# A change to a kernel

A Trainium2 kernel in raw Bass. Each change is traced through the code before it is run; then its result is given, and at the end why.

## The inputs

From the reference program:

~~~python
D_MODEL = 1024
BATCH = 1
SEQ = 256
DEPTH = 2
DEC_BATCH = 8
DEC_SEQ = 8
PAST_LEN = 1024
PAGE_SIZE = 128
D_MIX = D_MODEL
D_A = D_MIX // 2
H_A = 4
DV_A = D_A // H_A
DQK_A = DV_A // 2
D_B = D_MIX - D_A
H_B = 4
DK_B = D_B // H_B
DV_B = D_B // H_B
CONV_W = 4
CHUNK = 64
Q_BLOCK = 128
D_FF = 2816
N_EXPERTS = 8
TOP_K = 2
D_FF_E = 2816
ALPHA = (2 * DEPTH) ** 0.25
BETA_INIT = (8 * DEPTH) ** -0.25
LN_EPS = 1e-5
N_DENSE = (DEPTH + 1) // 2
N_MOE = DEPTH // 2
A_Q = 2 * H_A * DQK_A
A_K = 2 * H_A * DQK_A
A_V = H_A * DV_A
B_QKV = 3 * D_B
B_BETA = H_B
B_DECAY = H_B
B_GATE = D_B
D_IN = A_Q + A_K + A_V + B_QKV + B_BETA + B_DECAY + B_GATE
SPLIT_IDX = (A_Q, A_Q + A_K, A_Q + A_K + A_V, A_Q + A_K + A_V + B_QKV,
             A_Q + A_K + A_V + B_QKV + B_BETA, A_Q + A_K + A_V + B_QKV + B_BETA + B_DECAY)
kernel_name = 'hymba_diffattn_gdn_deepnorm_adaln_step'
~~~

The reference program's inputs, by name, type and shape:

~~~text
x_prompt: float32 [1, 256, 1024]
x_sample: float32 [8, 8, 1024]
cache_k: float32 [2, 80, 128, 4, 128]
cache_v: float32 [2, 80, 128, 4, 128]
state_conv: float32 [2, 8, 3, 1536]
state_delta: float32 [2, 8, 4, 128, 128]
page_table: int32 [8, 8]
c_prompt: float32 [1, 1024]
c_sample: float32 [8, 1024]
w_in: float32 [2, 1024, 3592]
w_out: float32 [2, 1024, 1024]
lam_params: float32 [2, 4, 64]
subln_a: float32 [2, 128]
conv_w: float32 [2, 4, 1536]
a_log: float32 [2, 4]
dt_bias: float32 [2, 4]
norm_b: float32 [2, 128]
ada_w: float32 [2, 1024, 6144]
ada_b: float32 [2, 6144]
ln1_g: float32 [2, 1024]
ln1_b: float32 [2, 1024]
ln2_g: float32 [2, 1024]
ln2_b: float32 [2, 1024]
dense_w_up: float32 [1, 1024, 5632]
dense_w_down: float32 [1, 2816, 1024]
moe_router: float32 [1, 1024, 8]
moe_router_b: float32 [1, 8]
moe_w_up: float32 [1, 8, 1024, 5632]
moe_w_down: float32 [1, 8, 2816, 1024]
~~~

## The kernel

This version passes the check below. Parts that the changes do not touch are left out, as marked.

~~~python
from contextlib import ExitStack
import math
import numpy as np
import concourse.bass as bass
from concourse import mybir
ALU = mybir.AluOpType
ACT = mybir.ActivationFunctionType
AX = mybir.AxisListType
F32 = mybir.dt.float32
I32 = mybir.dt.int32
P = 128
D = 1024
KT = D // P
# ... lines 14 to 17 left out
NTOK = SEQ + NS
DEPTH = 2
H = 4
DQK = 64
PAST = 1024
# ... lines 23 to 31 left out
ALPHA = (2 * DEPTH) ** 0.25
LN_EPS = 1e-5
NEG = -1e30
LAM_INIT = [0.8 - 0.6 * math.exp(-0.3 * l) for l in range(DEPTH)]
SLOPE = [2.0 ** (-8.0 * (h + 1) / H) for h in range(H)]
LEVELS = [1, 2, 4, 8, 16, 32, 64]
# ... lines 38 to 54 stand in the diff
C_ROW = C_LOW + 64
C_IOTA = C_ROW + 3
C_GRP = C_IOTA + NTOK
C_PAIR = C_GRP + 9
C_KQ = C_PAIR + 64
C_QV = C_KQ + 64
NC = C_QV + 8
# ... lines 62 to 79 left out
def constant_tables():
# ... lines 81 to 104 left out
    for qt in range(2):
        q, k = qt * P + np.arange(P)[:, None], np.arange(SEQ)[None, :]
        dp[:, qt] = np.where(q >= k, k - q, NEG)
    ds = (np.arange(PAST)[None, :] - (PAST + rt[:, None])).astype(np.float32)
# ... lines 109 to 118 left out
        self.eng, self.sem, self.n, self.extra, self.start = eng, sem, 0, 0, 0
# ... lines 120 to 128 left out
def trunk_kernel(nc, x_p, x_s, cache_k, cache_v, st_conv, st_delta, ptab, c_p, c_s, w_in, w_out, lam_p,
# ... lines 130 to 132 left out
    with ExitStack() as ctx:
        def sb(name, shape, dt=F32):
            return ctx.enter_context(nc.sbuf_tensor(name, shape, dt))
        def sem(name):
            return ctx.enter_context(nc.semaphore(name))
        ps = ctx.enter_context(nc.psum_tensor("ps", [P, 8, 512], F32))
# ... lines 139 to 151 left out
        mod = sb("mod", [P, DEPTH, 48, 9])
# ... lines 153 to 158 left out
        va = piece(3 * 512).rearrange("p (a n) -> p a n", a=3)
        vrow = piece(4 * P).rearrange("p (a n) -> p a n", a=4)
# ... lines 161 to 165 left out
        kst = piece(3 * 512).rearrange("p (a n) -> p a n", a=3)
        vecT = sb("vecT", [P, 3, P])
        siluC = sb("siluC", [P, KT, 32])
        C = sb("C", [P, NC])
# ... lines 170 to 201 left out
        oA = cut(H * NTOK).rearrange("p (h t) -> p h t", h=H)
        ptr = ptb[:, 0:4, :].rearrange("p a n -> p (a n)").rearrange("p (a n) -> p a n", a=2)
# ... lines 204 to 208 left out
        Gb_e1, bbs1, QK1, XT1, qd1, kd1 = [g4() for _ in range(6)]
# ... lines 210 to 217 left out
        hrow = cut(3 * D).rearrange("p (a n) -> p a n", a=3)
        frow = cut(3 * D).rearrange("p (a n) -> p a n", a=3)
        XE = cut(KT * XN).rearrange("p (k t) -> p k t", k=KT)
        Sel, SelG = [cut(3 * XN).rearrange("p (a t) -> p a t", a=3) for _ in range(2)]
        GT = cut(3 * NTOK).rearrange("p (a t) -> p a t", a=3)
        silB = hT
        at[0] = 0
# ... lines 225 to 230 stand in the diff
            return t.rearrange("p (h t) -> p h t", h=H)[:, :, 0:a]
        s_tab = sem("tables_loaded")
        s_pt = sem("page_table_loaded")
        s_ones = sem("ones_written")
        s_full = [sem(f"chunk_loaded_{i}") for i in range(RING)]
        s_chunk = sem("chunk_done")
        s_vecT = sem("vectors_transposed")
        s_vec = sem("vectors_copied")
        s_xt = sem("x_transposed")
        s_silc = sem("silu_c")
# ... lines 241 to 247 stand in the diff
        s_sq = sem("ln_squared")
        s_var = sem("ln_var")
# ... lines 250 to 281 left out
        s_pO = sem("p_out")
# ... lines 283 to 372 left out
        block = ctx.enter_context(nc.Block())
        def full(pos, e=0):
# ... lines 375 to 380 stand in the diff
        def moe_slot(p, nk, W):
            return ring[:, (POS_MLP[1] + p) % RING, 0:nk * W].rearrange("p (k n) -> p k n", n=W)
        def moe_done(p, i):
            return s_chunk, POS_MLP[1] + p + 1 + i * PAIR_POS
# ... lines 385 to 394 left out
        def classes(eng, i):
            return [eng.value_load(cls[0:1, bass.ds(i + PAIRS * x, 1)], min_val=0, max_val=2) for x in range(2)]
        def wsrc(w, col):
            return w[:, bass.ds(col, CH)].rearrange("(k p) n -> p k n", p=P)
        N_TAB = [0]
        def tables(sp):
            def ld(dst, src):
                N_TAB[0] += 16
                sp.dma_start(dst, src).then_inc(s_tab, 16)
# ... lines 404 to 417 left out
            for l in range(DEPTH):
                ld(wba[:, l * KT:(l + 1) * KT, :], w_in[l][:, 3072:3080].rearrange("(k p) n -> p k n", p=P))
                ld(lamb[:, l, :], lam_p[l:l + 1].rearrange("o a b -> o (a b)").to_broadcast([P, 256]))
                ld(adt[:, 0, l, :], a_log[l:l + 1, :].to_broadcast([P, H]))
                ld(adt[:, 1, l, :], dt_bias[l:l + 1, :].to_broadcast([P, H]))
            ld(wr[:, 0:KT, :], m_r[0].rearrange("(k p) n -> p k n", p=P))
            ld(brb[:], m_rb[0:1, :].to_broadcast([P, NE]))
        N_TABLES = 16 * 26
        @block.sync
        def _(sp):
            tables(sp)
            assert N_TAB[0] == N_TABLES, N_TAB[0]
            sp.dma_start(pt_sb[:], ptab.rearrange("(o a) b -> o (a b)", o=1)).then_inc(s_pt, 16)
            def load(dst, src, pos, e=0, first=False):
# ... lines 432 to 444 stand in the diff
                        p = pos + 2 * j + part
                        load(chunk(p), wsrc(w_up, part * FF + CH * j), p, e)
                for d in range(4):
                    for n, (f0, nf) in enumerate(DN_ROWS):
                        p = pos + 2 * UP + 3 * d + n
                        load(chunk(p)[:, 0:nf, :],
                             w_dn[f0 * P:(f0 + nf) * P, CH * d:CH * (d + 1)].rearrange("(k p) n -> p k n", p=P), p, e)
                for p in range(pos + MLP_CH, pos + MLP_POS):
                    sp.wait_ge(s_chunk, p - RING + 1 + e * MLP_POS)
                    sp.sem_inc(full(p)[0], 16)
            for l in range(DEPTH):
                if l > 0:
                    sp.wait_ge(s_chunk, POS_VO[l - 1] + N_VO)
                sp.dma_start(rowb[0:24, :], st_conv[l].rearrange("s r n -> (s r) n")).then_inc(s_hist, 16)
                for c in range(N_WIN):
# ... lines 460 to 467 stand in the diff
                    sp.wait_ge(s_mB, 3 * l)
                    sp.wait_ge(s_out, 16 * 8 * l)
                def v_pages(s):
                    for p in range(NPG):
                        pg = sp.value_load(pt_sb[0:1, bass.ds(s * NPG + p, 1)], min_val=0, max_val=NPOOL - 1)
                        if l or not isinstance(s, int):
                            sp.wait_ge(s_vd, 64 * l + s * NPG + p - 7)
                        sp.dma_start(vring[:, p, :], cache_v[l, bass.ds(pg, 1)].rearrange("o k h d -> (o k) (h d)")
                                     ).then_inc(s_vf[p], 16)
                v_pages(0)
                with sp.Fori(1, NSEQ) as s:
# ... lines 479 to 481 left out
                else:
                    sp.wait_ge(s_route, 1)
                    with sp.Fori(0, PAIRS) as i:
# ... lines 485 to 487 left out
                        def slot(p, dst, src):
                            sp.wait_ge(s_chunk, POS_MLP[1] + p - RING + 1 + i * PAIR_POS)
                            sp.dma_start(dst, src.rearrange("(k p) n -> p k n", p=P)).then_inc(moe_full(p, i)[0], 16)
# ... lines 491 to 503 left out
        def _(pool):
            link = Chain(pool, s_cp)
            nc.gpsimd.memset(onesm[:], 1.0).then_inc(s_ones, 1)
            nc.gpsimd.memset(mean1[:], 1.0 / D).then_inc(s_ones, 1)
# ... lines 508 to 512 left out
            nc.gpsimd.memset(siluC[:], 0.0).then_inc(s_ones, 1)
            nc.gpsimd.memset(wba[:, DEPTH * KT:, :], 0.0).then_inc(s_ones, 1)
# ... lines 515 to 554 left out
        def _(pe):
            mm, tr = nc.tensor.matmul, nc.tensor.transpose
            def ln(n):
                for k in range(KT):
                    pe.wait_ge(s_lnin, KT * n + k + 1)
                    m = mm(ps[:, 0, 0:NTOK], mean1[:], xT[:, k, :], start=(k == 0), stop=(k == KT - 1))
                m.then_inc(s_mean, 1)
                for k in range(KT):
                    if k % 2 == 0:
                        pe.wait_ge(s_sq, 4 * n + k // 2 + 1)
                    m = mm(ps[:, 1, 0:NTOK], mean1[:], sq[:, k, :], start=(k == 0), stop=(k == KT - 1))
                m.then_inc(s_var, 1)
            def take(pos, e=0):
                pe.wait_ge(*full(pos, e))
                return chunk(pos)
# ... lines 570 to 589 left out
            def up(pos, e, nff, rhs, n):
                for j in range(UP):
# ... lines 592 to 595 left out
                    two_tiles(w, b, rhs, n).then_inc(s_chunk, 1)
                    w = take(pos + 2 * j + 1, e)
                    two_tiles(w, b + 2, rhs, n).then_inc(s_chunk, 1)
                pe.wait_ge(s_ff, nff + UP)
            def dense():
                up(POS_MLP[0], 0, 0, hT, NTOK)
                for d in range(4):
                    for i, (f0, nf) in enumerate(DN_ROWS):
# ... lines 604 to 608 left out
                        m.then_inc(s_chunk, 1 + (MLP_POS - MLP_CH if d == 3 and i == 2 else 0))
# ... lines 610 to 620 left out
            def big_slot(ci, j, i, h):
# ... lines 622 to 640 left out
                if len(halves) == 1:
                    m.then_inc(s_chunk, 1)
                elif h == 1:
                    m.then_inc(s_chunk, 2)
                elif q == 1:
                    m.then_inc(s_bh, 1)
            def small_slot(ci, cj, j, i):
# ... lines 648 to 672 left out
                if len(BIG[ci][0]) == 1:
                    m.then_inc(s_chunk, 1)
            def turn_small(cj, c, i):
                M, G = SMALL[cj]
                bank = 6 + c % 2
# ... lines 678 to 690 left out
            def down_big(ci, d, i):
# ... lines 692 to 699 left out
                m.then_inc(s_chunk, 1)
            def down_small(cj, d, i):
# ... lines 702 to 718 left out
                m.then_inc(s_chunk, 1)
# ... lines 720 to 769 left out
            for b, n in enumerate((100, 96, 64, 72)):
                m = tr(ps[:, 0, b * P:b * P + n], vrow[0:n, b, :], ident[0:n, 0:n])
            m.then_inc(s_vecT, 1)
            for k in range(KT):
                if k >= 4:
                    pe.wait_ge(s_lnin, k - 3)
                for t, (c0, nt) in enumerate(TILES):
# ... lines 777 to 809 stand in the diff
                    m = tr(ps[:, 7, 24 * f:24 * f + 24], rowb[0:24, f * P:(f + 1) * P], ident[0:24, 0:24])
                m.then_inc(s_histT, 1)
                for c in range(N_WIN):
                    w = take(POS_WIN[l] + c)
                    if c == 3:
                        pe.wait_ge(s_histc, l + 1)
                    if c >= 4:
                        pe.wait_ge(s_pev, N_WIN * l + c - 3)
                    two_tiles(w, 2 * (c % 4), hT).then_inc(s_chunk, 1)
                pe.wait_ge(s_pev, N_WIN * (l + 1))
                narrow(wba[:, l * KT:, :], 6)
                for c in range(2):
                    w = take(POS_VO[l] + c)
                    for t, (c0, nt) in enumerate(TILES):
                        for k in range(KT):
                            m = mm(ps[0:nt, 3 * c + t, 0:CH], hT[:, k, c0:c0 + nt], w[:, k, :],
                                   start=(k == 0), stop=(k == KT - 1))
                    m.then_inc(s_chunk, 1)
# ... lines 828 to 834 left out
                pe.wait_ge(s_pev, N_WIN * (l + 1))
# ... lines 836 to 849 left out
                units = [(h, qt) for h in range(H) for qt in range(2)]
                def scores(u):
                    h, qt = units[u]
                    nk = P * (qt + 1)
# ... lines 854 to 859 left out
                    for m_ in range(2):
                        r = slice(64 * m_, 64 * m_ + 64)
                        m = mm(ps[:, 2 * (u % 2) + m_, 0:nk], pA[r, h, qt * P:(qt + 1) * P],
                               pA[r, 4 + h, 0:nk], start=True, stop=True)
                    m.then_inc(s_pS, 1)
                scores(0)
# ... lines 866 to 871 stand in the diff
                    for kb in range(qt + 1):
# ... lines 873 to 885 stand in the diff
                    def turn(n):
                        pe.wait_ge(s_kf[n % 4], 16 * (4 * g + n // 4 + 1))
# ... lines 888 to 953 left out
                def prepare(T):
                    c0, nt = TILES[T]
# ... lines 956 to 1006 left out
                def outputs(T):
                    c0, nt = TILES[T]
# ... lines 1009 to 1073 left out
                levels((2,))
                pe.wait_ge(s_g2c, 17 * l + 17)
                outputs(2)
# ... lines 1077 to 1083 stand in the diff
                h_ready(2 * l + 1)
                if l == 0:
                    dense()
                else:
                    narrow(wr, 7)
                    narrow_rows(DEPTH, 6).then_inc(s_rt, 1)
                    for t, (c0, nt) in enumerate(TILES):
                        for k in range(KT):
                            m = tr(ps[0:nt, 2 * t + k // 4, (k % 4) * P:(k % 4 + 1) * P], hT[:, k, c0:c0 + nt], ident)
                    m.then_inc(s_hrT, 1)
                    pe.wait_ge(s_sel, 1)
                    for t, (c0, nt) in enumerate(TILES):
# ... lines 1096 to 1106 left out
                ln(4 * l + 3)
            pe.wait_ge(s_lnin, KT * 8 + KT)
            for t, (c0, nt) in enumerate(TILES):
                for k in range(KT):
                    m = tr(ps[0:nt, 2 * t + k // 4, (k % 4) * P:(k % 4 + 1) * P], xT[:, k, c0:c0 + nt], ident)
                m.then_inc(s_yT, 1)
        @block.scalar
        def _(act):
            A = nc.scalar.activation
            link = Chain(act, s_ca)
            def ln_stats(n):
                for p in range(4):
                    act.wait_ge(s_xc, 4 * n + p + 1)
                    A(sq[:, 2 * p:2 * p + 2, :], xc[:, 2 * p:2 * p + 2, :], ACT.Square).then_inc(s_sq, 1)
                act.wait_ge(s_var, n + 1)
# ... lines 1122 to 1128 stand in the diff
                      bias=mod[:, l, 24 * half + k, 0:1]).then_inc(s_h, 1)
            def ln_post(n, l, half):
                ln_stats(n)
                for k in range(KT):
                    act.wait_ge(s_xn, 4 * n + k // 2 + 1)
                    c = 32 * half + 8 * l + k
                    A(xT[:, k, :], xc[:, k, :], ACT.Identity, scale=vecT[:, 2, c:c + 1],
                      bias=vecT[:, 2, c + 16:c + 17]).then_inc(s_lnin, 1)
# ... lines 1137 to 1142 left out
            cps = ps[:, 0, 3 * P:3 * P + 72]
            A(vecT[:, 0, 0:100], ps[:, 0, 0:100], ACT.Copy).then_inc(s_vec, 1)
            A(vecT[:, 1, 0:96], ps[:, 0, P:P + 96], ACT.Copy).then_inc(s_vec, 1)
# ... lines 1146 to 1163 stand in the diff
                ln_mod(4 * l, l, 0)
                act.wait_ge(s_histT, l + 1)
                A(pBs[:, :, :, 0:3], ps[:, 7, 0:288].rearrange("p (f s r) -> p f s r", f=12, r=3), ACT.Copy).then_inc(s_histc, 1)
# ... lines 1167 to 1169 left out
                for c in range(N_WIN):
                    act.wait_ge(s_chunk, POS_WIN[l] + c + 1)
                    b = 2 * (c % 4)
                    if c < 4:
                        A(pA[:, 2 * c:2 * c + 2, :], ps[:, b:b + 2, 0:NTOK], ACT.Copy,
                          scale=DQK ** -0.5 if c < 2 else 1.0).then_inc(s_pev, 1)
                    elif c < 10:
                        f = 2 * (c - 4)
                        A(pB[:, f:f + 2, 3:3 + SEQ], ps[:, b:b + 2, 0:SEQ], ACT.Copy)
                        link(A(pBs[:, f:f + 2, :, 3:11], ps[:, b:b + 2, SEQ:NTOK].rearrange("p a (s r) -> p a s r", r=8), ACT.Copy))
# ... lines 1180 to 1206 left out
                for u in range(8):
                    h, qt = u // 2, u % 2
                    nk = P * (qt + 1)
                    act.wait_ge(s_pM, 8 * l + u + 1)
                    for m_ in range(2):
                        m = A(scb[:, u % 2, 512 * m_:512 * m_ + nk], scb[:, u % 2, 512 * m_:512 * m_ + nk], ACT.Exp,
                              bias=small[:, 100 + 4 * (u % 2) + m_:101 + 4 * (u % 2) + m_],
                              accum_out=small[:, 102 + 4 * (u % 2) + m_:103 + 4 * (u % 2) + m_])
# ... lines 1215 to 1226 stand in the diff
                        act.wait_ge(s_sS, NPAIR * l + i)
                    for a in range(2):
                        for m_ in range(2):
                            r = slice(64 * m_, 64 * m_ + 64)
                            m = A(qbd[r, a, :, 16 * a + 8 * m_:16 * a + 8 * m_ + 8],
                                  pA[r, 0:H, bass.ds(SEQ + a * DSEQ + i * (2 * DSEQ), DSEQ)], ACT.Copy)
                    m.then_inc(s_qb, 1)
                def pair_k(i, ns):
                    g = NPAIR * l + i
                    for n in ns:
                        act.wait_ge(s_kt, 16 * g + n + 1)
                        if not (l == 0 and isinstance(i, int) and i == 0 and n < 2):
                            act.wait_ge(s_kmm, 16 * g + n - 1)
                        A(ktb[:, n % 2, :], ps[:, n % 2, :], ACT.Copy).then_inc(s_ktA, 1)
# ... lines 1241 to 1243 left out
                def pair_out(i):
# ... lines 1245 to 1248 left out
                    A(ptb[:, 0:4, :], ps[:, 5, :].rearrange("p (a n) -> p a n", a=4), ACT.Copy).then_inc(s_sTc, 1)
                    for a in range(2):
                        act.wait_ge(s_sV, 2 * g + a + 1)
                        A(ob[:, a, :], ps[:, 7 - 2 * a, 0:P], ACT.Copy).then_inc(s_ob, 1)
                    act.wait_ge(s_oT, g + 1)
                    A(oA[:, :, bass.ds(SEQ + i * (2 * DSEQ), 2 * DSEQ)].rearrange("p h (a t) -> p h a t", a=2),
                      ps[:, 6, 0:64].rearrange("p (a h t) -> p h a t", a=2, h=H), ACT.Copy).then_inc(s_sO, 1)
# ... lines 1256 to 1270 left out
                for h in range(H + 1):
                    if h < H:
                        if h >= 2:
                            act.wait_ge(s_os, H * l + h - 1)
                        A(ctmp[:, h % 2, :], oA[:, h, :], ACT.Square).then_inc(s_oq, 1)
# ... lines 1276 to 1281 left out
                def prepare(T):
                    c0, nt = TILES[T]
# ... lines 1284 to 1296 left out
                def levels(tiles):
                    nt = TILES[tiles[0]][1]
                    for v in range(3 if tiles[0] == 2 else 7):
                        for x, T in enumerate(tiles):
                            i0 = 17 * l + (14 if T == 2 else 0) + len(tiles) * v + x
                            act.wait_ge(s_g1, i0 + 1)
                            A(c3(PREP[T][10], nt)[0:nt], c3(ps[0:nt, LEVEL_BANKS[T][0], :], nt), ACT.Copy).then_inc(s_g1c, 1)
                def outputs(T):
                    c0, nt = TILES[T]
                    n = 3 * l + T
                    smp = T == 2
                    if smp:
                        act.wait_ge(s_kqS, l + 1)
                        act.wait_ge(s_g2c, 17 * l + 17)
                        A(Rsb, ps[:, 1:3, :].rearrange("p b n -> p (b n)"), ACT.Copy).then_inc(s_kqc, 1)
# ... lines 1312 to 1316 left out
                    A(rr[0:nt, :], ps[0:nt, 2, :], ACT.Copy).then_inc(s_gr, 1)
                    act.wait_ge(s_gV, n + 1)
                    A(vn[0:nt, :], ps[0:nt, 3, :], ACT.Copy).then_inc(s_gv, 1)
# ... lines 1320 to 1340 left out
                def silu(pos, e, n0, n, first):
                    for j in range(UP):
                        act.wait_ge(s_chunk, pos + 2 * j + 1 + e * MLP_POS)
# ... lines 1344 to 1346 left out
                def pack(ci, cj, i):
                    N = places(ci, cj)[3]
                    for k in range(KT):
                        act.wait_ge(s_xeT, KT * i + k + 1)
                        A(XE[:, k, 0:N], ps[:, k, 0:N], ACT.Copy).then_inc(s_xe, 1)
# ... lines 1352 to 1375 left out
                def turn_small(cj, c, i):
                    M, G = SMALL[cj]
                    bank = 6 + c % 2
# ... lines 1379 to 1390 left out
                def gate_rows(ci, cj, i):
                    act.wait_ge(*moe_done(DN_POS + 22, i))
                    A(frow[:, 0, :].rearrange("p (b n) -> p b n", b=2), ps[:, 0:2, :], ACT.Copy).then_inc(s_fr, 1)
# ... lines 1394 to 1396 left out
                    for r, nr in enumerate(blocks):
                        act.wait_ge(s_gtT, 6 * i + per * (r + 1))
                        A(GT[0:nr, r, :], ps[0:nr, banks[r], 0:NTOK], ACT.Copy).then_inc(s_gt, per)
# ... lines 1400 to 1412 left out
                else:
                    act.wait_ge(s_out, 16 * 8 * DEPTH)
                    act.wait_ge(s_hrT, 1)
                    for t, (c0, nt) in enumerate(TILES):
                        A(hrow[0:nt, t, :].rearrange("p (a n) -> p a n", a=2), ps[0:nt, 2 * t:2 * t + 2, :], ACT.Copy).then_inc(s_hr, 1)
# ... lines 1418 to 1423 left out
            for t, (c0, nt) in enumerate(TILES):
                act.wait_ge(s_yT, t + 1)
                A(yrow[0:nt, t, :].rearrange("p (a n) -> p a n", a=2), ps[0:nt, 2 * t:2 * t + 2, :], ACT.Copy).then_inc(s_y, 1)
        @block.vector
        def _(dve):
            V = nc.vector
            link = Chain(dve, s_cd)
            def ln(n):
                dve.wait_ge(s_mean, n + 1)
                for p in range(4):
                    V.tensor_tensor(xc[:, 2 * p:2 * p + 2, :], xT[:, 2 * p:2 * p + 2, :],
                                    ps[:, 0:1, 0:NTOK].to_broadcast([P, 2, NTOK]), ALU.subtract).then_inc(s_xc, 1)
                dve.wait_ge(s_rstd, n + 1)
                for p in range(4):
                    V.tensor_tensor(xc[:, 2 * p:2 * p + 2, :], xc[:, 2 * p:2 * p + 2, :],
                                    rstd[:, 0:1, :].to_broadcast([P, 2, NTOK]), ALU.mult).then_inc(s_xn, 1)
            def seqs(t):
                return t.rearrange("p k (s r) -> p k s r", r=DSEQ)
            def per_seq(l, f0, nf):
# ... lines 1443 to 1455 stand in the diff
                t = seqs(ctmp[:, :, 0:NS])
                dve.wait_ge(s_lnin, KT * (4 * l + 2 * half + 1) + k0)
                link(V.tensor_tensor(t, seqs(src[:, :, SEQ:NTOK]), per_seq(l, g0, 2), ALU.mult))
                V.tensor_tensor(xT[:, k0:k0 + 2, SEQ:], xT[:, k0:k0 + 2, SEQ:], ctmp[:, :, 0:NS], ALU.add).then_inc(s_lnin, 2)
            for k in range(KT):
# ... lines 1461 to 1478 stand in the diff
                    m = V.tensor_reduce(lamw[:, a:a + 1], ctmp[:, 0, 0:64], AX.X, ALU.add)
                    if a == 0:
# ... lines 1481 to 1484 left out
                link(V.tensor_scalar(lamc[:, l, 0:1], lamw[:, 4:5], -LAM_INIT[l], None, ALU.add))
                link(V.scalar_tensor_tensor(out=lamc[:, l, 1:2], in0=C[:, C_ROW + 2:C_ROW + 3], scalar=lamc[:, l, 0:1],
# ... lines 1487 to 1493 stand in the diff
                for f in range(12):
                    dve.wait_ge(s_pev, N_WIN * l + 5 + f // 2)
# ... lines 1496 to 1500 left out
                    wc = lambda i: vecT[:, 1, 48 * l + 12 * i + f:48 * l + 12 * i + f + 1]
                    V.tensor_scalar(out_p, pB[:, f, 0:SEQ], wc(0), None, ALU.mult)
                    link(V.tensor_scalar(out_s, smp[:, :, 0:DSEQ], wc(0), None, ALU.mult))
                    for i in range(1, CW):
                        m = V.scalar_tensor_tensor(out=out_p, in0=pB[:, f, i:i + SEQ], scalar=wc(i), in1=out_p, op0=ALU.mult, op1=ALU.add)
                        m = V.scalar_tensor_tensor(out=out_s, in0=smp[:, :, i:i + DSEQ], scalar=wc(i), in1=out_s, op0=ALU.mult, op1=ALU.add)
# ... lines 1507 to 1522 left out
                for c in range(2):
                    dve.wait_ge(s_chunk, POS_VO[l] + c + 1)
# ... lines 1525 to 1533 left out
                V.tensor_copy(kst[0:NS, 2, :], ps[0:NS, 2, :]).then_inc(s_kst, 1)
# ... lines 1535 to 1547 left out
                def p_max(uu):
                    h, qt = uu // 2, uu % 2
                    nk = P * (qt + 1)
                    dve.wait_ge(s_pS, 8 * l + uu + 1)
                    if uu >= 2:
                        dve.wait_ge(s_pT, 8 * l + uu - 1)
                    for m_ in range(2):
                        m = V.scalar_tensor_tensor(out=scb[:, uu % 2, 512 * m_:512 * m_ + nk], in0=dP[:, qt, 0:nk], scalar=SLOPE[h],
                                                   in1=ps[:, 2 * (uu % 2) + m_, 0:nk], op0=ALU.mult, op1=ALU.add)
                    link(m)
                    V.tensor_reduce(small[:, 100 + 4 * (uu % 2):102 + 4 * (uu % 2)],
                                    scb[:, uu % 2, 0:1024].rearrange("p (a n) -> p a n", a=2)[:, :, 0:nk],
                                    AX.X, ALU.max, negate=True).then_inc(s_pM, 1)
                def p_probs(uu):
                    nk = P * (uu % 2 + 1)
                    b = 102 + 4 * (uu % 2)
                    dve.wait_ge(s_pE, 8 * l + uu + 1)
                    link(V.reciprocal(small[:, b:b + 2], small[:, b:b + 2]))
                    link(V.tensor_scalar(small[:, b + 1:b + 2], small[:, b + 1:b + 2], lamc[:, l, 0:1], None, ALU.mult))
                    p1, p2 = scb[:, uu % 2, 0:nk], scb[:, uu % 2, 512:512 + nk]
                    link(V.tensor_scalar(p1, p1, small[:, b:b + 1], None, ALU.mult))
                    V.scalar_tensor_tensor(out=p1, in0=p2, scalar=small[:, b + 1:b + 2], in1=p1, op0=ALU.mult, op1=ALU.add).then_inc(s_pA, 1)
                p_max(0)
# ... lines 1571 to 1577 stand in the diff
                    if l or not (isinstance(i, int) and i == 0):
                        dve.wait_ge(s_sT, g)
                    V.scalar_tensor_tensor(out=scb[:, 0, 0:PAST], in0=dS[:], scalar=C[:, C_ROW:C_ROW + 1],
                                           in1=ps[:, 2:4, :].rearrange("p a n -> p (a n)"), op0=ALU.mult, op1=ALU.add)
                    link(V.scalar_tensor_tensor(out=scb[:, 0, PAST:PAST + NS], in0=dN[:, bass.ds(i, 1), :].rearrange("p o n -> p (o n)"),
                                                scalar=C[:, C_ROW:C_ROW + 1], in1=ps[:, 4, 0:NS], op0=ALU.mult, op1=ALU.add))
# ... lines 1584 to 1588 left out
                    if l or not (isinstance(i, int) and i == 0):
# ... lines 1590 to 1611 left out
                def prepare(T):
                    c0, nt = TILES[T]
# ... lines 1614 to 1650 left out
                def right_side(T):
                    c0, nt = TILES[T]
# ... lines 1653 to 1670 left out
                def sample_states():
# ... lines 1672 to 1684 left out
                    V.tensor_tensor(c3(oG, nt), c3(ps[:, 4, :], nt), c3(qd, nt), ALU.add).then_inc(s_goa, 1)
# ... lines 1686 to 1693 left out
                def mix(T):
                    c0, nt = TILES[T]
# ... lines 1696 to 1698 left out
                    V.scalar_tensor_tensor(out=mixT[:, 4:8, c0:c0 + nt], in0=c3(oG, nt), scalar=vecT[:, 0, 98 + l:99 + l],
                                           in1=pA[:, 8:12, c0:c0 + nt], op0=ALU.mult, op1=ALU.mult).then_inc(s_mB, 1)
# ... lines 1701 to 1716 left out
                    m = V.tensor_copy(kqp[:, h, 0:NSEQ, 8:16], c3(qd, NS)[:, h, :].rearrange("p (s t) -> p s t", t=DSEQ))
                m.then_inc(s_kq, 1)
                right_side(2)
# ... lines 1720 to 1726 stand in the diff
                ln(4 * l + 1)
                ln_mod(4 * l + 2, l, 1)
                dve.wait_ge(s_xa, 2 * l + 2)
                def swiglu(pos, e, n0, n, js):
                    for j in js:
                        dve.wait_ge(s_sil, n0 + j + 1)
                        dve.wait_ge(s_chunk, pos + 2 * j + 2 + e * MLP_POS)
                        b = 4 * (j % 2) + 2
                        V.tensor_tensor(ff[:, 2 * j:2 * j + 2, 0:n], sil[:, j % 2, :, 0:n], ps[:, b:b + 2, 0:n], ALU.mult).then_inc(s_ff, 1)
                def select(ci, cj, eb, es, table, what):
                    so, N = places(ci, cj)[2:4]
                    for t in range(3):
                        for e, c0, c1 in ((eb, 0, so), (es, so, N)):
                            col = lambda w: route[:, w, t, bass.ds(e, 1)]
                            m = V.tensor_scalar(table[:, t, c0:c1], C[:, C_IOTA:C_IOTA + c1 - c0], col(2), col(what), ALU.is_equal, ALU.mult)
# ... lines 1742 to 1795 left out
                def pair(i, final=False):
# ... lines 1797 to 1801 left out
                    for k in range(KT):
                        dve.wait_ge(s_cb, KT * i + k + 1)
                        dve.wait_ge(s_fa, KT * (i + 1))
                        V.tensor_tensor(mixT[:, k, :], mixT[:, k, :], ps[:, k, 0:NTOK], ALU.add).then_inc(s_fa, 1)
                if l == 0:
                    swiglu(POS_MLP[0], 0, 0, NTOK, range(UP))
                    for d in range(4):
                        dve.wait_ge(s_chunk, POS_MLP[0] + 2 * UP + 3 * d + 3)
                        residual(ps[:, 2 * d:2 * d + 2, :], 2 * d, l, 1)
                else:
                    dve.wait_ge(s_nar, DEPTH + 1)
# ... lines 1813 to 1859 left out
                    V.tensor_scalar(order[:], small[:, 16:24], -1.0, None, ALU.add).then_inc(s_route, 1)
# ... lines 1861 to 1866 left out
                    V.tensor_tensor(cls[:], small[:, 32:40], small[:, 40:48], ALU.add).then_inc(s_route, 1)
                    dve.wait_ge(s_out, 16 * 8 * DEPTH)
# ... lines 1869 to 1903 left out
~~~

## The check

Each version is built for the chip and then run in the instruction-level simulator with its race detector on. The run must end, and the outputs must be finite and agree with the reference within bounds. A version can fail by a data race, a semaphore race, a deadlock, NaN or inf, wrong values, a read of memory that it has not written, or a refusal by the build. The simulator fills memory that was never written with NaN and refuses most reads of bytes that still belong to an earlier tile.

## Change 1, to the kernel above

~~~diff
--- before.py
+++ after.py
@@ -38,17 +38,20 @@
 TILES = [(0, 128), (128, 128), (256, 64)]
 RING = 6
 CH = 256
-ADA_CH = 6 * D // CH
+ADA_EARLY = 2 * D // CH
+ADA_LATE = 4 * D // CH
 WIN_COLS = [0, 256, 512, 768] + [1536 + 256 * j for j in range(6)] + [3080, 3336]
 N_WIN = len(WIN_COLS)
-N_VO = 6
+N_VO = 6 + ADA_LATE
 UP = FF // CH
 DN_ROWS = [(0, 8), (8, 8), (16, 6)]
 MLP_CH = 2 * UP + 4 * len(DN_ROWS)
 MLP_POS = 36
-POS_WIN = [2 * ADA_CH, 2 * ADA_CH + N_WIN + N_VO + MLP_POS]
+POS_WIN = [2 * ADA_EARLY, 2 * ADA_EARLY + N_WIN + N_VO + MLP_POS]
 POS_VO = [p + N_WIN for p in POS_WIN]
 POS_MLP = [p + N_VO for p in POS_VO]
+POS_ADA = [p + 2 for p in POS_VO]
+POS_WO = [p + 2 + ADA_LATE for p in POS_VO]
 C_ID, C_TRI, C_TRIS, C_SAME, C_LEV = 0, 128, 256, 320, 384
 C_SEQM = C_LEV + 7 * 128
 C_LOW = C_SEQM + 8
@@ -225,6 +228,7 @@
         ffS = piece(FT * P).rearrange("p (f t) -> p f t", f=FT)
         silS, ffr = [piece(512) for _ in range(2)]
         sil = kst[:, :, :].rearrange("p a n -> p (a n)")[:, 0:4 * NTOK].rearrange("p (b a t) -> p b a t", b=2, a=2)
+        mrow = vrow.rearrange("p a n -> p (a n)").rearrange("p (a n) -> p a n", a=2)
         ident = C[:, C_ID:C_ID + P]
         tri = C[:, C_TRI:C_TRI + P]
         def c3(t, a):
@@ -241,7 +245,6 @@
         s_adE = sem("mod_rows")
         s_adT = sem("mod_turned")
         s_modev = sem("mod_copied")
-        s_mod = sem("mod_ready")
         s_lnin = sem("ln_input")
         s_mean = sem("ln_mean")
         s_xc = sem("ln_centered")
@@ -375,6 +378,15 @@
             return s_full[pos % RING], 16 * (pos // RING + 1) + e * (16 * MLP_POS // RING)
         def chunk(pos):
             return ring[:, pos % RING, :].rearrange("p (k n) -> p k n", n=CH)
+        def ada_chunk(n):
+            if n < 2 * ADA_EARLY:
+                return n // ADA_EARLY, n % ADA_EARLY, n
+            l, c = divmod(n - 2 * ADA_EARLY, ADA_LATE)
+            return l, ADA_EARLY + c, POS_ADA[l] + c
+        def mods(l, half=0, gate=False):
+            if half == 0 and not gate:
+                return s_modev, ADA_EARLY * (l + 1)
+            return s_modev, 2 * ADA_EARLY + ADA_LATE * l + (4 if half == 0 else 16 if gate else 12)
         def moe_full(p, i):
             n = POS_MLP[1] + p
             return s_full[n % RING], 16 * (n // RING + 1) + i * (16 * PAIR_POS // RING)
@@ -432,13 +444,9 @@
                 if not first:
                     sp.wait_ge(s_chunk, pos - RING + 1 + e * MLP_POS)
                 sp.dma_start(dst, src).then_inc(full(pos)[0], 16)
-            for c in range(RING):
-                load(chunk(c), wsrc(ada_w[0], CH * c), c, first=True)
-            for l in range(DEPTH):
-                with sp.Fori(1 if l == 0 else 0, ADA_CH // RING) as i:
-                    for c in range(RING):
-                        sp.wait_ge(s_chunk, ADA_CH * l + c - RING + 1 + i * RING)
-                        sp.dma_start(chunk(c), wsrc(ada_w[l], i * (RING * CH) + CH * c)).then_inc(s_full[c], 16)
+            for n in range(2 * ADA_EARLY):
+                l, c, pos = ada_chunk(n)
+                load(chunk(pos), wsrc(ada_w[l], CH * c), pos, first=n < RING)
             def mlp(w_up, w_dn, pos, e=0):
                 for j in range(UP):
                     for part in range(2):
@@ -460,8 +468,11 @@
                     load(chunk(POS_WIN[l] + c), wsrc(w_in[l], WIN_COLS[c]), POS_WIN[l] + c)
                 for c in range(2):
                     load(chunk(POS_VO[l] + c), wsrc(w_in[l], 1024 + CH * c), POS_VO[l] + c)
+                for c in range(ADA_EARLY, ADA_EARLY + ADA_LATE):
+                    p = POS_ADA[l] + c - ADA_EARLY
+                    load(chunk(p), wsrc(ada_w[l], CH * c), p)
                 for c in range(4):
-                    load(chunk(POS_VO[l] + 2 + c), wsrc(w_out[l], CH * c), POS_VO[l] + 2 + c)
+                    load(chunk(POS_WO[l] + c), wsrc(w_out[l], CH * c), POS_WO[l] + c)
                 if l == 0:
                     sp.wait_ge(s_pt, 16)
                 else:
@@ -777,33 +788,33 @@
                     m = tr(ps[:, 1 + k % 4, c0:c0 + nt], xrow[0:nt, t, k * P:(k + 1) * P], ident[0:nt, 0:nt])
                 m.then_inc(s_xt, 1)
             pe.wait_ge(s_silc, 1)
-            def turn_mod(c, n):
+            def ada_rows(n, bank, c0, copied):
+                w = take(ada_chunk(n)[2])
+                if copied:
+                    pe.wait_ge(s_adE, copied)
+                for k in range(KT):
+                    g = 32 * (k % 4)
+                    m = mm(ps[g:g + 32, bank, c0:c0 + CH], siluC[:, k, :], w[:, k, :], start=(k < 4), stop=(k >= 4))
+                m.then_inc(s_chunk, 1)
+            def ada_turn(n, bank, c0, free):
                 pe.wait_ge(s_adE, n + 1)
-                if not (isinstance(n, int) and n < 2):
-                    pe.wait_ge(s_modev, n - 1)
+                if free:
+                    pe.wait_ge(s_modev, free)
                 for o in range(2):
-                    m = mm(ps[:, 5 * (c % 2), 16 * o:16 * o + 9], kst[:, c % 2, o * P:(o + 1) * P], C[:, C_GRP:C_GRP + 9],
+                    m = mm(ps[:, bank, c0 + 16 * o:c0 + 16 * o + 9], mrow[:, n % 2, o * P:(o + 1) * P], C[:, C_GRP:C_GRP + 9],
                            start=True, stop=True)
                 m.then_inc(s_adT, 1)
-            def ada(i):
-                for c in range(RING):
-                    n = i * RING + c
-                    pe.wait_ge(s_full[c], 16 + 16 * i)
-                    if c >= 2 or not isinstance(i, int):
-                        pe.wait_ge(s_adE, n - 1)
-                    for k in range(KT):
-                        g = 32 * (k % 4)
-                        m = mm(ps[g:g + 32, 6 + c % 2, 0:CH], siluC[:, k, :], chunk(c)[:, k, :], start=(k < 4), stop=(k >= 4))
-                    m.then_inc(s_chunk, 1)
-                    if c >= 1 or not isinstance(i, int):
-                        turn_mod((c - 1) % RING, n - 1)
-            ada(0)
-            with pe.Fori(1, DEPTH * ADA_CH // RING) as i:
-                ada(i)
-            turn_mod(RING - 1, DEPTH * ADA_CH - 1)
-            pe.wait_ge(s_modev, DEPTH * ADA_CH)
+            for n in range(2 * ADA_EARLY):
+                ada_rows(n, 6 + n % 2, 0, max(n - 1, 0))
+                if n >= 1:
+                    ada_turn(n - 1, 5, 0, n - 1)
+                if n == 4:
+                    ln(0)
+            ada_turn(2 * ADA_EARLY - 1, 5, 0, 2 * ADA_EARLY - 1)
+            pe.wait_ge(s_modev, 2 * ADA_EARLY)
             for l in range(DEPTH):
-                ln(4 * l)
+                if l > 0:
+                    ln(4 * l)
                 h_ready(2 * l)
                 pe.wait_ge(s_hist, 16 * (l + 1))
                 for f in range(12):
@@ -866,6 +877,9 @@
                 for u, (h, qt) in enumerate(units):
                     if u + 1 < 8:
                         scores(u + 1)
+                    n = 2 * ADA_EARLY + ADA_LATE * l + 2 * u
+                    ada_rows(n, 6, 0, n)
+                    ada_rows(n + 1, 6, CH, 0)
                     pe.wait_ge(s_pA, 8 * l + u + 1)
                     if u >= 1:
                         pe.wait_ge(s_pTc, 8 * l + u)
@@ -873,13 +887,16 @@
                         m = tr(ps[:, 4, kb * P:(kb + 1) * P], scb[:, u % 2, kb * P:(kb + 1) * P], ident)
                     m.then_inc(s_pT, 1)
                     pe.wait_ge(s_pTc, 8 * l + u + 1)
-                    if u >= 2:
-                        pe.wait_ge(s_pO, 8 * l + u - 1)
+                    if u >= 1:
+                        pe.wait_ge(s_pO, 8 * l + u)
                     for kb in range(qt + 1):
-                        m = mm(ps[:, 5 + u % 2, 0:P], va[:, kb, h * P:(h + 1) * P], ptr[:, u % 2, kb * P:(kb + 1) * P],
+                        m = mm(ps[:, 5, 0:P], va[:, kb, h * P:(h + 1) * P], ptr[:, u % 2, kb * P:(kb + 1) * P],
                                start=(kb == 0), stop=(kb == qt))
                     m.then_inc(s_pV, 1)
+                    ada_turn(n, 7, 0, n)
+                    ada_turn(n + 1, 7, 32, 0)
                 pe.wait_ge(s_pO, 8 * (l + 1))
+                pe.wait_ge(s_modev, 2 * ADA_EARLY + ADA_LATE * (l + 1))
                 def pair_scores(i):
                     g = NPAIR * l + i
                     early = l == 0 and isinstance(i, int) and i == 0
@@ -1077,7 +1094,7 @@
                 pe.wait_ge(s_mB, 3 * (l + 1))
                 pe.wait_ge(s_mA, H * (l + 1))
                 for c in range(4):
-                    w = take(POS_VO[l] + 2 + c)
+                    w = take(POS_WO[l] + c)
                     two_tiles(w, 2 * c, mixT).then_inc(s_chunk, 1)
                 ln(4 * l + 1)
                 ln(4 * l + 2)
@@ -1122,7 +1139,9 @@
                 link(A(lnv[:], ps[:, 1, 0:NTOK], ACT.Ln, bias=cols[:, 0:1]))
                 A(rstd[:, 0, :], lnv[:], ACT.Exp, scale=-0.5).then_inc(s_rstd, 1)
             def ln_mod(n, l, half):
-                ln_stats(n)
+                if n > 0:
+                    ln_stats(n)
+                act.wait_ge(*mods(l, half))
                 for k in range(KT):
                     act.wait_ge(s_xn, 4 * n + k // 2 + 1)
                     A(hT[:, k, 0:SEQ], xc[:, k, 0:SEQ], ACT.Identity, scale=mod[:, l, 24 * half + 8 + k, 0:1],
@@ -1146,18 +1165,16 @@
             A(vecT[:, 2, 0:64], ps[:, 0, 2 * P:2 * P + 64], ACT.Copy).then_inc(s_vec, 1)
             link(A(siluC[:, :, 0:1], cps[:, 0:8].rearrange("p (k o) -> p k o", o=1), ACT.Silu))
             A(siluC[:, :, 1:9], cps[:, 8:72].rearrange("p (s k) -> p k s", k=8), ACT.Silu).then_inc(s_silc, 1)
-            def mod_rows(i):
-                for c in range(RING):
-                    n = i * RING + c
-                    act.wait_ge(s_chunk, n + 1)
-                    if c >= 2 or not isinstance(i, int):
-                        act.wait_ge(s_adT, n - 1)
-                    A(kst[:, c % 2, 0:CH], ps[:, 6 + c % 2, 0:CH], ACT.Copy).then_inc(s_adE, 1)
-            mod_rows(0)
-            with act.Fori(1, DEPTH * ADA_CH // RING) as i:
-                mod_rows(i)
+            def mod_rows(n, bank, c0):
+                act.wait_ge(s_chunk, ada_chunk(n)[2] + (2 if c0 == 0 and bank == 6 and n >= 2 * ADA_EARLY else 1))
+                if n >= 2:
+                    act.wait_ge(s_adT, n - 1)
+                A(mrow[:, n % 2, :], ps[:, bank, c0:c0 + CH], ACT.Copy).then_inc(s_adE, 1)
+            for n in range(2 * ADA_EARLY):
+                mod_rows(n, 6 + n % 2, 0)
+                if n == 4:
+                    ln_stats(0)
             for l in range(DEPTH):
-                act.wait_ge(s_mod, 2 * (l + 1))
                 act.wait_ge(s_vec, 3)
                 act.wait_ge(s_lam, 3 * l + 1)
                 A(lamw[:, 2:4], lamw[:, 0:2], ACT.Exp).then_inc(s_lam, 1)
@@ -1215,12 +1232,15 @@
                         if m_ == 0:
                             link(m)
                     m.then_inc(s_pE, 1)
+                    n = 2 * ADA_EARLY + ADA_LATE * l + 2 * u
+                    mod_rows(n, 6, 0)
+                    mod_rows(n + 1, 6, CH)
                     act.wait_ge(s_pT, 8 * l + u + 1)
                     if u >= 2:
                         act.wait_ge(s_pV, 8 * l + u - 1)
                     A(ptr[:, u % 2, 0:nk], ps[:, 4, 0:nk], ACT.Copy).then_inc(s_pTc, 1)
                     act.wait_ge(s_pV, 8 * l + u + 1)
-                    A(oA[:, h, qt * P:(qt + 1) * P], ps[:, 5 + u % 2, 0:P], ACT.Copy).then_inc(s_pO, 1)
+                    A(oA[:, h, qt * P:(qt + 1) * P], ps[:, 5, 0:P], ACT.Copy).then_inc(s_pO, 1)
                 act.wait_ge(s_qbz, l + 1)
                 def pair_q(i):
                     if l or not (isinstance(i, int) and i == 0):
@@ -1443,13 +1463,17 @@
                 m = mod[:, l, f0:f0 + nf, 1:9].rearrange("p k (s o) -> p k s o", o=1)
                 return m.to_broadcast([P, nf, NSEQ, DSEQ])
             def ln_mod(n, l, half):
-                ln(n)
+                if n > 0:
+                    ln(n)
+                dve.wait_ge(*mods(l, half))
                 dve.wait_ge(s_xn, 4 * (n + 1))
                 link(V.tensor_tensor(seqs(hT[:, :, SEQ:]), seqs(xc[:, :, SEQ:]), per_seq(l, 24 * half + 8, 8), ALU.mult))
                 V.tensor_tensor(seqs(hT[:, :, SEQ:]), seqs(hT[:, :, SEQ:]), per_seq(l, 24 * half, 8), ALU.add).then_inc(s_hs, 1)
                 V.tensor_scalar(xT[:], xT[:], ALPHA, None, ALU.mult).then_inc(s_xa, 1)
             def residual(src, k0, l, half):
                 g0 = 24 * half + 16 + k0
+                if k0 == 0:
+                    dve.wait_ge(*mods(l, half, True))
                 for o in range(2):
                     V.scalar_tensor_tensor(out=xT[:, k0 + o, 0:SEQ], in0=src[:, o, 0:SEQ], scalar=mod[:, l, g0 + o, 0:1],
                                            in1=xT[:, k0 + o, 0:SEQ], op0=ALU.mult, op1=ALU.add)
@@ -1461,18 +1485,18 @@
                 dve.wait_ge(s_xt, k + 1)
                 V.tensor_copy(xT[:, k, :], ps[:, 1 + k % 4, 0:NTOK]).then_inc(s_lnin, 1)
             dve.wait_ge(s_vec, 3)
-            for l in range(DEPTH):
-                with dve.Fori(0, ADA_CH // RING) as i:
-                    for c in range(RING):
-                        dve.wait_ge(s_adT, ADA_CH * l + c + 1 + i * RING)
-                        b = vecT[:, 0, bass.ds(48 * l + 2 * c + i * (2 * RING), 2)].rearrange("p (a o) -> p a o", o=1)
-                        V.tensor_tensor(mod[:, l, bass.ds(2 * c + i * (2 * RING), 2), :],
-                                        ps[:, 5 * (c % 2), 0:32].rearrange("p (a n) -> p a n", a=2)[:, :, 0:9],
-                                        b.to_broadcast([P, 2, 9]), ALU.add).then_inc(s_modev, 1)
-                dve.wait_ge(s_modev, ADA_CH * (l + 1))
-                for half in range(2):
-                    f = 24 * half + 8
-                    V.tensor_scalar(mod[:, l, f:f + 8, :], mod[:, l, f:f + 8, :], 1.0, None, ALU.add).then_inc(s_mod, 1)
+            def mod_add(n, bank, c0):
+                l, c, _ = ada_chunk(n)
+                dve.wait_ge(s_adT, n + (2 if bank == 7 and c0 == 0 else 1))
+                V.scalar_tensor_tensor(out=mod[:, l, 2 * c:2 * c + 2, :],
+                                       in0=ps[:, bank, c0:c0 + 32].rearrange("p (a n) -> p a n", a=2)[:, :, 0:9],
+                                       scalar=1.0 if c // 4 in (1, 4) else 0.0,
+                                       in1=vecT[:, 0, 48 * l + 2 * c:48 * l + 2 * c + 2].rearrange("p (a o) -> p a o", o=1).to_broadcast([P, 2, 9]),
+                                       op0=ALU.add, op1=ALU.add).then_inc(s_modev, 1)
+            for n in range(2 * ADA_EARLY):
+                if n == 4:
+                    ln(0)
+                mod_add(n, 5, 0)
             for l in range(DEPTH):
                 for a in range(2):
                     link(V.tensor_tensor(ctmp[:, 0, 0:64], lamb[:, l, 128 * a:128 * a + 64], lamb[:, l, 128 * a + 64:128 * a + 128], ALU.mult))
@@ -1487,7 +1511,6 @@
                                             in1=C[:, C_ROW + 1:C_ROW + 2], op0=ALU.mult, op1=ALU.add))
                 V.tensor_scalar(lamw[:, 5:6], vecT[:, 0, 96 + l:97 + l], 1.0 - LAM_INIT[l], None, ALU.mult).then_inc(s_lam, 1)
                 dve.wait_ge(s_lam, 3 * l + 3)
-                dve.wait_ge(s_mod, 2 * (l + 1))
                 ln_mod(4 * l, l, 0)
                 dve.wait_ge(s_histc, l + 1)
                 link(V.memset(pB[:, :, 0:3], 0.0))
@@ -1571,7 +1594,13 @@
                 for uu in range(8):
                     if uu + 1 < 8:
                         p_max(uu + 1)
+                    n = 2 * ADA_EARLY + ADA_LATE * l + 2 * uu
+                    if uu > 0:
+                        mod_add(n - 2, 7, 0)
+                        mod_add(n - 1, 7, 32)
                     p_probs(uu)
+                mod_add(n, 7, 0)
+                mod_add(n + 1, 7, 32)
                 def pair(i):
                     g = NPAIR * l + i
                     dve.wait_ge(s_sS, g + 1)
@@ -1720,7 +1749,7 @@
                 sample_states()
                 mix(2)
                 for c in range(4):
-                    dve.wait_ge(s_chunk, POS_VO[l] + 2 + c + 1)
+                    dve.wait_ge(s_chunk, POS_WO[l] + c + 1)
                     if c == 0:
                         dve.wait_ge(s_xa, 2 * l + 1)
                     residual(ps[:, 2 * c:2 * c + 2, :], 2 * c, l, 0)
~~~

### Trace

1. Hunks in order.
- Constants: ADA_EARLY = 2048/256 = 8, ADA_LATE = 16, N_WIN = 12, N_VO = 22. POS_WIN = [16, 86], POS_VO = [28, 98], POS_ADA = [30, 100], POS_WO = [46, 116], POS_MLP = [50, 120].
- `mrow`: `vrow` seen as [P, 2, 256].
- `s_mod` removed.
- Helpers `ada_chunk`, `mods`.
- SP: 16 early ada loads; 16 late loads per layer between V and w_out chunks.
- PE: `ada_rows` (early banks 6/7), `ada_turn` (early bank 5), `ln(0)` at n = 4; in the attention loop rows to bank 6, turns to bank 7, PV to bank 5; exit wait on `s_modev`; `POS_WO`.
- ACT: `ln_mod` waits `mods`; `mod_rows` into `mrow`; `ln_stats(0)` at n = 4; `oA` copy from bank 5.
- DVE: `mods` waits, `mod_add` with the +1 folded in, `ln(0)` at n = 4, `POS_WO`.

2. Ring counts. `full(pos)` is 16·(pos//6 + 1), which needs every position loaded once in order. Early 0–15, win 16–27, V 28–29, ada 30–45, w_out 46–49, MLP 50–85, win 86–97, up to w_out 116–119. PE increments `s_chunk` in the same order, since late rows come after V chunks and before `POS_WO`. POS_MLP[1] was 48+54+18 = 120 and is now 120, so the MoE slots stay. `sp.wait_ge(s_chunk, POS_VO[0] + N_VO)` is 50, met after w_out. Contiguous.

3. SP order. Load of position 46 waits `s_chunk` ≥ 41, position 49 waits ≥ 44. Those come from ada rows at positions up to 43, unit u = 6 of the prompt attention. Does that loop need the later `v_pages`? It reads `va`, `ptr`, `scb`, not `vring`. Before the change the last w_out load (POS_VO+5) waited only for the first V chunk. The pages now start later, without a cycle in the printed lines.

4. `mods` against chunk contents. Chunk c fills `mod[:, l, 2c:2c+2]`. Half 0 shift and scale are columns 0–15, c = 0–7: `s_modev` ≥ 8 (l=0), 16 (l=1). Gate 16–23 is c = 8–11: base+4. Shift and scale 24–39 are c = 12–19: base+12. Gate 40–47: base+16. The old +1 covered columns 8–15 and 32–39, that is c = 4–7 and 16–19, so `c // 4 in (1, 4)` matches. Bias index 48l + 2c is unchanged. DVE's own waits on `s_modev` cover its same-engine reads.

5. `mrow` first write. `vrow` is DMA-loaded and read by the first PE transposes (`s_vecT`). ACT `mod_rows(0)` waits `s_chunk` ≥ 1, raised by a later matmul. The Trainium skill, "TensorE: Matmul & The Clock Gate", states that matmuls start and end in program order, so the transposes are done. Overwrites: `mod_rows(n)` waits `s_adT` ≥ n−1, turn n−2, the reader of slot n%2. Other later uses of `vrow` are not in the printed lines.

6. Early loop, n = 0..15. Rows n into bank 6+n%2 wait `s_adE` ≥ n−1, the copy of n−2 from that bank. Turn m waits `s_adE` ≥ m+1 and `s_modev` ≥ m, so bank 5 was read by DVE for m−1. `mod_add(m)` waits `s_adT` ≥ m+1. Each `ada_turn` adds one to `s_adT` in n order. Closed.

7. `ln(0)` at n = 4. PE order: rows 4, turn 3, mean into bank 0, wait `s_sq`, variance into bank 1. Turn 3 needs `s_adE` 4 and `s_modev` 3. DVE runs `mod_add` 0–3, then `ln(0)`. ACT runs `mod_rows` 0–4 (needs `s_chunk` 5, `s_adT` 3), then `ln_stats(0)`. DVE `s_xc` follows the mean, ACT squares, PE variance, ACT rstd, DVE finishes; PE then does rows 5 and turn 4. No cycle. Bank 0: ACT's reads of the vectors end with the Silu that raises `s_silc`, and PE waits `s_silc` first; DVE has waited `s_vec` 3. The old turns also wrote bank 0 at this stage behind the same wait. Bank 1: DVE copies of k = 0, 4 precede `s_lnin` 8, awaited in `ln`. The mean is read by DVE before `s_xc`.

8. Exit from the early loop. `pe.wait_ge(s_modev, 16)` implies all copies and turns done, so the `rowb` transposes into bank 7 are safe.

9. Late loop, l = 0, n = 16+2u. At u = 0, `ada_rows(16, 6, 0, 16)` waits `s_adE` 16. Bank 6's earlier users include win chunks (covered by `s_pev` 12) and `narrow(wba, 6)`. The old code first wrote bank 6 at u = 1's PV, much later. The reader of the narrow results and its wait are in omitted lines. Bank 7's first late write comes at the end of u = 0; its earlier readers are also partly omitted.

10. Bank 6 sharing. Rows n in columns 0–255 and n+1 in 256–511. Each group's four `start` matmuls cover four quadrants. The Trainium skill, "PSUM — Partial Sum Buffer", says a first matmul clears bits, not data, over bank and quadrant; group n is finished before n+1 starts, so its sums stay. ACT `mod_rows(n)` waits pos+2 = 32 at u = 0, after both groups. Next unit's rows wait `s_adE` ≥ n+2 (18), after both copies. No PE write overlaps an ACT read.

11. Bank 7. Turn n waits `s_adE` n+1 and `s_modev` n (DVE read n−1 done). Turn n+1 waits `s_adE` n+2. DVE `mod_add(n, 7, 0)` waits `s_adT` n+2, after both turns; columns 0–24 and 32–56. Both reads precede the next turn's wait n+2.

12. Deadlock by hand, middle unit u. DVE: `p_max(u+1)`, `mod_add(n−2)`, `mod_add(n−1)` need `s_adT` n, raised at the end of PE unit u−1, before PE waits `s_pA` u+1. `scores(u+1)` follows it on PE. ACT: exp u, `mod_rows(n)` needs rows n+1 (issued before PE's `s_pA` wait) and `s_adT` n−1; `mod_rows(n+1)` needs `s_adT` n. PE turns of unit u need `s_adE` n+2, given by ACT before its `s_pT` wait, and `s_modev` n, given before `p_probs(u)`. Rows at unit u need ACT's copies of unit u−1. Last unit n = 30: DVE adds 30, 31 after the loop; PE waits `s_modev` 32. For l = 1, n runs 32–47, exit 48. No cycle.

13. PV on bank 5 alone. PE waits `s_pO` ≥ 8l+u, the copy of unit u−1; ACT reads after `s_pV`. At u = 0 the old code also used bank 5. The exit wait on `s_modev` orders the pair phase's use of banks 6 and 7 after all late reads, since turn 31 followed `s_adE` 32; for bank 5 `pe.wait_ge(s_pO, 8 * (l + 1))` does so.

14. Operands. `scalar_tensor_tensor` has one PSUM input and an SBUF broadcast, 3-D shapes [P, 2, 9]; legal. `siluC` persists unchanged. The Exp with `accum_out` keeps its link; added copies follow it.

15. Weighing. Counts, mod columns and bank hand-offs close in printed lines. The riskiest new access is the bank 6 pair of row groups against ACT's copy, closed by the pos+2 wait in `mod_rows` and `ada_rows(n, 6, 0, n)`. The open point is the bank 6 write at u = 0 after `narrow`, whose reader is omitted. No printed fault; forecast is a pass.

Verdict before the run: it passes the check (chance of passing: 66 in 100).

### Result

The version passed the check. It also gave the right result on a Trainium2 chip.

## Why change 1 passed

A near version failed with a data race:

~~~text
PsumBankConflict: PSUM bank conflict (core 0): DVE READ(ps) and the earlier PE WRITE(ps) both use PSUM bank 7, partitions 0-31, and nothing orders them: the earlier instruction is PE instruction #675 and engine DVE is only synchronized with PE instructions through #673.
Prior Instruction I-3143 :  PE Matmult out=[dt.float32@ps_set+3632:[[4096, 128], [1, 9]]] in=[dt.float32@C_set+1675:[[1820, 128], [1, 9]], dt.float32@arena_set+1920:[[6212, 128], [1, 128]]] start_tensor_calc=True stop_tensor_calc=True tile_size=(128, 128) tile_position=(0, 0)  update:S[mod_turned]++1
[cut]
~~~

From that version to this one:

~~~diff
--- before.py
+++ after.py
@@ -1488,5 +1488,5 @@
             def mod_add(n, bank, c0):
                 l, c, _ = ada_chunk(n)
-                dve.wait_ge(s_adT, n + 1)
+                dve.wait_ge(s_adT, n + (2 if bank == 7 and c0 == 0 else 1))
                 V.scalar_tensor_tensor(out=mod[:, l, 2 * c:2 * c + 2, :],
                                        in0=ps[:, bank, c0:c0 + 32].rearrange("p (a n) -> p a n", a=2)[:, :, 0:9],
~~~

The change puts two `ada_turn` outputs into one PSUM bank: `ada_turn(n, 7, 0, n)` writes from column 0 and `ada_turn(n + 1, 7, 32, 0)` from column 32. The deciding rule is in the Trainium skill, "PSUM — Partial Sum Buffer": two engines on one bank and quadrant collide even at disjoint columns, so the guard goes by bank. The message applies the same rule.

The line that holds it is in `mod_add`: `dve.wait_ge(s_adT, n + (2 if bank == 7 and c0 == 0 else 1))`. Each turn adds one to `s_adT`, so n + 2 means both turns have finished before DVE reads the bank. For n = 16 the wait is 18.

The near version waited only n + 1, which is 17 there. For n = 28, DVE's read of the column 0 block was then unordered with turn n + 1. The message fits. DVE is synchronized "through #673", the conflicting write is #675, and a turn is two matmuls. I-3143 carries `update:S[mod_turned]++1` and writes 9 elements at `ps_set+3632`, which is 7·512 + 48, the `c0 + 16 * o` of c0 = 32, o = 1. The unit is the seventh, u = 6, n = 28.

The reverse direction is closed by `pe.wait_ge(s_modev, free)` with free = n at the next unit's first turn.

The trace in hindsight. Step 11 decided it: `mod_add(n, 7, 0)` waits `s_adT` n + 2, after both turns. Step 15 named the bank 6 pair as riskiest, while the near version broke on bank 7.

Step 11's "columns 0–24 and 32–56" is a span: the reads are 0–8, 16–24, 32–40 and 48–56. Step 7's "The mean is read by DVE before `s_xc`" holds: the four subtracts that read the mean raise `s_xc` when they complete. Step 3 is wrong about the old code: the load at POS_VO + 5 waited for `s_chunk` ≥ POS_VO (`pos - RING + 1`), which is the last `WIN_COLS` chunk and not the first V chunk. The verdict does not depend on it.

Steps 5 and 9 rested on left-out lines: other uses of `vrow`, and the earlier readers of banks 6 and 7. The pass settles both doubts for the race detector.

To carry over. When a change packs two matmul outputs into different columns of one PSUM bank and quadrant, check that the reader of the first block waits for the increment of the last matmul into that bank or of a later one, unless the second write itself waits for that read, and that the next write there waits for both reads.
